# A change to a kernel

A Trainium2 kernel in raw Bass for eight cores. Each change is traced through the code before it is run; then its result is given, and at the end why.

## The inputs

From the reference program:

~~~python
D_MODEL = 1024
BATCH = 1
SEQ = 256
DEPTH = 1
PLE_DIM = 256
MOBA_HEADS = 8
MOBA_HEAD_DIM = 64
MOBA_BLOCK = 256
MOBA_TOPK = 3
MOBA_Q_CHUNK = 32
ROPE_THETA = 500000.0
PARTIAL_ROT = MOBA_HEAD_DIM // 4
MOBA_W = MOBA_HEADS * MOBA_HEAD_DIM
MLA_HEADS = 8
MLA_Q_LORA = 512
MLA_KV_LORA = 256
MLA_NOPE = 64
MLA_ROPE = 32
MLA_V = 64
MLA_QK = MLA_NOPE + MLA_ROPE
MLA_ROPE_THETA = 10000.0
ATTN_Q_BLOCK = 128
PEER_HEADS = 8
PEER_N_KEYS = 128
PEER_N_EXPERTS = PEER_N_KEYS * PEER_N_KEYS
PEER_KEY_DIM = 256
PEER_TOPK = 16
PEER_TOKEN_CHUNK = 128
N_BRANCH = 2
IN_SPLITS = [MOBA_W, 2 * MOBA_W, 3 * MOBA_W, 3 * MOBA_W + MLA_Q_LORA,
             3 * MOBA_W + MLA_Q_LORA + MLA_KV_LORA,
             3 * MOBA_W + MLA_Q_LORA + MLA_KV_LORA + MLA_ROPE,
             3 * MOBA_W + MLA_Q_LORA + MLA_KV_LORA + MLA_ROPE + D_MODEL]
IN_COLS = 3 * MOBA_W + MLA_Q_LORA + MLA_KV_LORA + MLA_ROPE + N_BRANCH * D_MODEL
DEEPNORM_ALPHA = (2.0 * DEPTH) ** 0.25
NEG_INF = -1e30
def setup_inputs(seed: int = 0) -> dict:
    key = jax.random.key(seed)
    ks = jax.random.split(key, 24)
    f32 = jnp.float32
    L, D = DEPTH, D_MODEL
    def nrm(k, shape, scale):
        return jax.random.normal(k, shape, f32) * scale
    return {
        "x": nrm(ks[0], (BATCH, SEQ, D), 1.0),
        "p": nrm(ks[1], (DEPTH, BATCH, SEQ, PLE_DIM), 1.0),
        "w_in": nrm(ks[2], (L, D, IN_COLS), D ** -0.5),
        "b_gates": nrm(ks[3], (L, N_BRANCH, D), 0.02),
        "mla_q_norm": 1.0 + nrm(ks[4], (L, MLA_Q_LORA), 0.02),
        "w_q_up": nrm(ks[5], (L, MLA_Q_LORA, MLA_HEADS * MLA_QK), MLA_Q_LORA ** -0.5),
        "mla_kv_norm": 1.0 + nrm(ks[6], (L, MLA_KV_LORA), 0.02),
        "w_kv_up": nrm(ks[7], (L, MLA_KV_LORA, MLA_HEADS * (MLA_NOPE + MLA_V)), MLA_KV_LORA ** -0.5),
        "w_branch_moba": nrm(ks[8], (L, MOBA_W, D), MOBA_W ** -0.5),
        "w_branch_mla": nrm(ks[9], (L, MLA_HEADS * MLA_V, D), (MLA_HEADS * MLA_V) ** -0.5),
        "w_out": nrm(ks[10], (L, D, D), D ** -0.5 * DEEPNORM_BETA),
        "ln1_g": 1.0 + nrm(ks[11], (L, D), 0.02),
        "ln1_b": nrm(ks[12], (L, D), 0.02),
        "peer_w_q": nrm(ks[13], (L, D, PEER_HEADS * PEER_KEY_DIM), D ** -0.5),
        "peer_sub_keys": nrm(ks[14], (L, PEER_HEADS, 2, PEER_N_KEYS, PEER_KEY_DIM // 2), (PEER_KEY_DIM // 2) ** -0.5),
        "peer_u": nrm(ks[15], (L, PEER_N_EXPERTS, D), D ** -0.5),
        "peer_v": nrm(ks[16], (L, PEER_N_EXPERTS, D), DEEPNORM_BETA),
        "w_ple_proj": nrm(ks[17], (L, PLE_DIM, D), PLE_DIM ** -0.5 * DEEPNORM_BETA),
        "w_ple_gate": nrm(ks[18], (L, D, D), D ** -0.5),
        "b_ple_gate": nrm(ks[19], (L, D), 0.02),
        "ln2_g": 1.0 + nrm(ks[20], (L, D), 0.02),
        "ln2_b": nrm(ks[21], (L, D), 0.02),
    }
def setup_inputs(seed=0):
    import zlib
    import numpy as np
    out = dict(_drawn_inputs(seed))
    spreads = {}
    factors = {'b_gates': 8.0,
     'mla_q_norm': 7.383,
     'mla_kv_norm': 5.68,
     'b_ple_gate': 30.446,
     'ln2_g': 8.792,
     'ln2_b': 8.126}
    for name, (base, spread) in spreads.items():
        noise = np.random.default_rng([zlib.crc32(name.encode()), seed]).standard_normal(out[name].shape)
        drawn = base * np.exp(spread * noise) if base else spread * noise
        out[name] = __import__('jax').numpy.asarray(drawn.astype(out[name].dtype))
    for name, factor in factors.items():
        out[name] = (out[name] * factor).astype(out[name].dtype)
    return out
~~~

## The kernel

This version passes the check below. Parts that the changes do not touch are left out, as marked.

~~~python
from contextlib import ExitStack
import numpy as np
import concourse.bass as bass
from concourse import mybir
CORES = 8
P = 128
D = 1024
T = 256
NT = T // P
KD = D // P
TC = T // CORES
Q = P // TC
DQ = D // Q
KQ = DQ // P
H = 8
DH = 64
ROT = DH // 4
QLORA, KVLORA, ROPE = 512, 256, 32
DQK = DH + ROPE
W = H * DH
Q0, K0, V0, CQ0, CKV0 = 0, W, 2 * W, 3 * W, 3 * W + QLORA
GATE0 = CKV0 + KVLORA + ROPE
CKR = KVLORA + ROPE
KL, KK, KW = QLORA // P, KVLORA // P, W // P
PH, NK, DKH, TK = 8, 128, 128, 16
HP = 2 * PH
HQ = HP // Q
PLE = 256
KP = PLE // P
EXPERTS = NK * NK
GATHERS = PH * TK // Q
WARM, WARM_FROM = 3, 24
SLOTS = 8
LATE = 2
EXPERTS_FROM = (0, TK // 2, TK)
PLE_EARLY = 3
WE = 4
HALVES = 2
HC = DQ // HALVES
PROJ_BANKS = (2, 6)
ROUTE_BANKS = ((4, 5, 6), (0, 1, 3))
ALPHA = 2.0 ** 0.25
LN_EPS, RMS_EPS = 1e-5, 1e-6
NEG = -1e30
LOWEST = -3.0e38
F32 = mybir.dt.float32
U32 = mybir.dt.uint32
ALU = mybir.AluOpType
ACT = mybir.ActivationFunctionType
AX_X = mybir.AxisListType.X
C_ID, C_TOK, C_IOTA, C_POS, C_ROPE = 0, P, P + TC, P + TC + TK, P + TC + TK + 1
ROPE_W = 2 * ROT + 2 * ROPE
OWN = NT
C_QN = C_ROPE + (NT + 1) * ROPE_W
C_KVN = C_QN + KL
C_P = C_KVN + KK
C_COLS = C_P + KP * TC
R_GATE, R_LN1, R_PLE, R_LN2 = 0, 2, 4, 5
ROWS = 7
R_POS, R_SEL = ROWS * DQ, ROWS * DQ + T
ROW_CHUNKS = R_SEL // 512
KB = 1024
class Steps:
    def __init__(self, sem):
        self.sem = sem
        self.n = 0
    def done(self, ins):
        ins.then_inc(self.sem, 1)
        self.n += 1
    def wait(self, eng):
        eng.wait_ge(self.sem, self.n)
def memory(nc):
    m = {}
    base = -(-nc.sbuf_base // 32) * 32
    def put(name, shape, off, dt=F32):
        m[name] = nc.alloc_sbuf_tensor_at(name, shape, dt, offset=base + off)
        return off + -(-int(np.prod(shape[1:])) * 4 // 32) * 32
# ... lines 78 to 95 left out
    put("w_ple_gate", [P, KD, D], d)
    for s in range(SLOTS):
        half = SLOTS // 2
        put(f"uv{s}", [P, 2 * D], (b if s < half else a) + s % half * 2 * D * 4)
    o = put("consts", [P, C_COLS], d + 32 * KB)
# ... lines 101 to 171 left out
WIDE = ("w_k", "w_q", "w_v", "w_cq", "w_gate0", "w_gate1", "w_br", "w_out", "pwq0", "pwq1")
BLOCKS = ("w_ple_gate", "w_ple_proj")
GAP = 1024
PIECES = {"head": 2, "rows4": 1, "consts": 1, "w_k": 2, "w_q": 1, "w_v": 2, "w_cq": 1, "w_kv_up": 1, "w_q_up": 1,
          "w_gate0": 1, "w_gate1": 1, "w_br": 2, "w_out": 4, "subk": 1, "pwq0": 4, "pwq1": 4, "w_ple_gate": KD,
          "w_ple_proj": HALVES * KP}
SIGNALS = (
# ... lines 179 to 187 left out
def rope(nc, dve, dv, src, dst, tmp, table, heads, rot, done):
    half = rot // 2
    cos = table[:, 0:rot].unsqueeze(1).to_broadcast([P, heads, rot])
    sin = table[:, rot:2 * rot].unsqueeze(1).to_broadcast([P, heads, rot])
    a, b = (tmp[:, i, 0:heads * rot].rearrange("p (h d) -> p h d", d=rot) for i in range(2))
    dv.done(nc.vector.tensor_tensor(a, src, cos, ALU.mult))
    dv.done(nc.vector.tensor_tensor(b[:, :, 0:half], src[:, :, half:rot], sin[:, :, 0:half], ALU.mult))
    dv.done(nc.vector.tensor_tensor(b[:, :, half:rot], src[:, :, 0:half], sin[:, :, half:rot], ALU.mult))
    dv.wait(dve)
    done.done(nc.vector.tensor_tensor(dst, a, b, ALU.add))
    done.wait(dve)
def program(nc, io):
# ... lines 200 to 212 left out
    with ExitStack() as ctx:
        ps = [ctx.enter_context(nc.psum_tensor(f"bank{b}", [P, 512], F32)) for b in range(8)]
        s = {n: ctx.enter_context(nc.semaphore(n)) for n in SIGNALS}
        loaded = {n: [ctx.enter_context(nc.semaphore(f"{n}_piece{i}_in")) for i in range(count)] for n, count in PIECES.items()}
        v_in = [ctx.enter_context(nc.semaphore(f"late_v{i}_in")) for i in range(LATE)]
        uv_in = [ctx.enter_context(nc.semaphore(f"uv_slot{i}_in")) for i in range(SLOTS)]
        block = ctx.enter_context(nc.Block())
        def tile(bank, c, a, b):
            return ps[bank][c * TC:(c + 1) * TC, a:b]
        def cut(x, c):
            return x[:, c * TC:(c + 1) * TC]
        def arrived(eng, name, k=0):
            steps = m[name].shape[1] // PIECES[name]
            if k % steps == 0:
                eng.wait_ge(loaded[name][k // steps], 16)
        @block.sync
        def _(sp):
            def load(name, pieces=None):
                steps = m[name].shape[1] // PIECES[name]
                for i in range(PIECES[name]) if pieces is None else pieces:
                    k = slice(i * steps, (i + 1) * steps)
                    sp.dma_start(m[name][:, k], io[name][:, k]).then_inc(loaded[name][i], 16)
# ... lines 235 to 255 left out
        def _(pool):
            def gather(dst, table, index, arrived):
                pool.indirect_dma_start(out=dst, out_offset=None, in_=table, in_offset=bass.IndirectOffsetOnAxis(ap=index, axis=0)
                                        ).then_inc(arrived, 16)
            for g in range(GATHERS - LATE):
                if g in EXPERTS_FROM:
                    pool.wait_ge(s["experts_ready"], EXPERTS_FROM.index(g) + 1)
                if g >= SLOTS:
                    pool.wait_ge(s["values_done"], g - SLOTS + 1)
                else:
                    pool.wait_ge(s["pq_full"], g // (SLOTS // 2) + 1)
                gather(m[f"uv{g % SLOTS}"][:], io["uv"], m["expert"][:, g:g + 1], uv_in[g % SLOTS])
            halves = io["uv"].rearrange("e (w d) -> (e w) d", w=2)
            pool.wait_ge(s["late_experts_ready"], 1)
            for w in range(2):
                for i in range(LATE):
                    g = GATHERS - LATE + i
                    pool.wait_ge(s["values_done"], g - SLOTS + 1)
                    gather(m[f"uv{g % SLOTS}"][:, w * D:(w + 1) * D], halves, m["half_row"][:, w, i:i + 1],
                           (uv_in[g % SLOTS], v_in[i])[w])
            for k in range(PLE_EARLY, KD):
                pool.dma_start(m["w_ple_gate"][:, k], io["w_ple_gate"][:, k]).then_inc(loaded["w_ple_gate"][k], 16)
# ... lines 278 to 280 left out
        def _(pe):
            def all_tokens(name, bank, full):
                cols = m[name].shape[2]
                for k in range(KD):
                    arrived(pe, name, k)
                    for n in range(NT):
                        last = nc.tensor.matmul(ps[bank + n][:, 0:cols], m["xT"][:, k, n * P:(n + 1) * P],
                                                m[name][:, k, :], start=(k == 0), stop=(k == KD - 1))
                last.then_inc(full, 1)
            def quartered(bank, at, cols, stationary, name, first=True, begin=0, steps=None, between=None):
                steps = m[name].shape[1] if steps is None else steps
                for k in range(steps):
                    arrived(pe, name, begin + k)
                    for c in range(Q):
                        last = nc.tensor.matmul(tile(bank, c, at, at + cols), stationary(k),
                                                m[name][:, begin + k, c * cols:(c + 1) * cols],
                                                start=(first and k == 0), stop=(k == steps - 1))
                    if between and k < steps - 1:
                        between(k)
                return last
            def turn(bank, at, x, width=P):
                return nc.tensor.transpose(ps[bank][0:width, at:at + P], x, ident)
# ... lines 303 to 422 left out
            def repeat(c):
                nc.tensor.matmul(ps[(2, 7)[c // 2]][:, c % 2 * DQ:(c % 2 + 1) * DQ], m["select"][:, c].rearrange("p j t -> p (j t)"),
                                 m["h"][:], start=True, stop=True).then_inc(s["hrep_full"], 1)
# ... lines 426 to 447 left out
            def keep_warm(cols):
                nc.tensor.matmul(ps[3][:, 256:256 + cols], ident, m["h_rep"][:, 0:cols], start=True, stop=True)
            for g in range(GATHERS):
# ... lines 451 to 453 left out
                for c in range(Q):
                    last = nc.tensor.matmul(tile(7, c, 0, DQ), m["w_diag"][:, g % WE, :],
                                            m[f"uv{g % SLOTS}"][:, D + c * DQ:D + (c + 1) * DQ],
                                            start=(g == 0), stop=(g == GATHERS - 1))
                last.then_inc(s["values_done"], 1)
# ... lines 459 to 487 left out
            def copy(dst, src):
                return nc.scalar.activation(dst, src, ACT.Copy)
            def spread(i, z, centred, var_part, var_full, std_ready):
                nc.scalar.activation(warm[:, 0:1], ident[:, 0:1], ACT.Sqrt)
                act.wait_ge(centred, 1)
                nc.scalar.activation(m["squared"][:], z, ACT.Square, accum_out=squares[:, i:i + 1]).then_inc(var_part, 1)
                act.wait_ge(var_full, 1)
                nc.scalar.activation(root[:, i:i + 1], ps[0][:, 2:3], ACT.Sqrt, bias=ln_eps).then_inc(std_ready, 1)
# ... lines 496 to 564 left out
                copy(m["pq"][:, two, :].rearrange("p i d -> p (i d)"), ps[pq][:, 0:2 * DKH]).then_inc(s["pq_ready"], 1)
                act.wait_ge(s["pqT_full"], e + 1)
                copy(m["pqT"][:, two, :].rearrange("p i d -> p (i d)"), ps[turned][:, 0:2 * P]).then_inc(s["pqT_ready"], 1)
                act.wait_ge(s["hrep_full"], 2 * e + 2)
                copy(m["h_rep"][:, e * 512:(e + 1) * 512], ps[(2, 7)[e]][:, :]).then_inc(s["hrep_ready"], 1)
            act.wait_ge(s["gate_in"], 1)
            for e in range(2):
                last = nc.scalar.activation(m["ex"][:, e, :], m["best"][:, e, :], ACT.Exp, bias=nbest[:, e:e + 1],
                                            accum_out=total[:, e:e + 1])
            last.then_inc(s["gate_exp"], 1)
            for g in range(GATHERS):
                act.wait_ge(s["dot_ready"], g + 1)
                nc.scalar.activation(m["act_gelu"][:, g:g + 1], m["act"][:, g:g + 1], ACT.Gelu).then_inc(s["gelu_ready"], 1)
            nc.scalar.activation(warm[:, 1:2], ident[:, 0:1], ACT.Sigmoid)
            act.wait_ge(s["rT_full"], 1)
            copy(m["rT"][:, 0, :], ps[1][:, 0:P]).then_inc(s["rT_even"], 1)
            act.wait_ge(s["logits_full"], 1)
            nc.scalar.activation(m["ple"][:], ps[4][:, 0:DQ], ACT.Sigmoid).then_inc(s["ple_sig"], 1)
            nc.scalar.activation(warm[:, 0:1], ident[:, 0:1], ACT.Sqrt)
            for i in range(HALVES):
                half = slice(i * HC, (i + 1) * HC)
                act.wait_ge(s["mean2_part"], i + 1)
                nc.scalar.activation(m["squared"][:, half], m["z2"][:, half], ACT.Square,
                                     accum_out=squares2[:, i:i + 1]).then_inc(s["var2_part"], 1)
            act.wait_ge(s["bias2_ready"], 1)
            act.wait_ge(s["var2_full"], 1)
            nc.scalar.activation(root[:, 1:2], ps[3][:, 0:1], ACT.Sqrt, bias=var_bias).then_inc(s["std2_ready"], 1)
        @block.vector
        def _(dve):
            dv = Steps(s["dve_step"])
            ckv_ready, k_roped, q_roped, qm_roped = (Steps(x) for x in (s["ckv_ready"], s["k_roped"], s["q_roped"], s["qm_roped"]))
            def table(which, rot):
                o = C_ROPE + which * ROPE_W + (0 if rot == ROT else 2 * ROT)
                return m["consts"][:, o:o + 2 * rot]
            def scale_and_shift(i, z, gain, std_ready, out, done):
                dv.done(nc.vector.tensor_tensor(out, z, rows[:, gain, :], ALU.mult))
                dve.wait_ge(std_ready, 1)
                dv.done(nc.vector.reciprocal(root[:, i:i + 1], root[:, i:i + 1]))
                dv.wait(dve)
                nc.vector.scalar_tensor_tensor(out=out, in0=out, scalar=root[:, i:i + 1], in1=rows[:, gain + 1, :],
                                               op0=ALU.mult, op1=ALU.add).then_inc(done, 1)
            nc.vector.memset(rms_eps, RMS_EPS)
            nc.vector.memset(ln_eps, LN_EPS)
            for name in ("qz", "qnz", "qrT"):
                nc.vector.memset(m[name][:], 0.0)
            nc.vector.memset(m["krT"][:], 0.0).then_inc(s["zeroed"], 1)
            arrived(dve, "consts")
            nc.vector.tensor_copy(m["select"][:], ident.rearrange("p (c t) -> p c t", c=Q).unsqueeze(2).to_broadcast([P, Q, Q, TC]))
            nc.vector.tensor_scalar(m["avg"][:].rearrange("p (j t) -> p j t", j=Q), tok.unsqueeze(1).to_broadcast([P, Q, TC]),
                                    1.0 / D, None, ALU.mult)
            dve.wait_ge(s["rows_ready"], ROW_CHUNKS)
            nc.vector.tensor_scalar(m["mask"][:], ps[3 + ROW_CHUNKS][:, R_POS % 512:R_POS % 512 + T],
                                    m["consts"][:, C_POS:C_POS + 1], NEG, ALU.is_gt, ALU.mult).then_inc(s["consts_made"], 1)
            dve.wait_ge(s["ckv_root"], 1)
            dv.done(nc.vector.reciprocal(rs, rs))
            dv.wait(dve)
            for n in range(NT):
                dv.done(nc.vector.tensor_scalar(m["ckv"][:, n, 0:KVLORA], ps[n][:, 0:KVLORA], rs[:, n:n + 1], None, ALU.mult))
                rope(nc, dve, dv, ps[n][:, KVLORA:CKR].unsqueeze(1), m["ckv"][:, n, KVLORA:CKR].unsqueeze(1), m["rope_tmp"],
                     table(n, ROPE), 1, ROPE, ckv_ready)
            for n in range(NT):
                dve.wait_ge(s["k_copied"], n + 1)
                x = m["k"][:, n, :].rearrange("p (h d) -> p h d", d=DH)[:, :, 0:ROT]
                rope(nc, dve, dv, x, x, m["rope_tmp"], table(n, ROT), H, ROT, k_roped)
            dve.wait_ge(s["ckvT_full"], 1)
            nc.vector.tensor_tensor(m["ckvT"][:], ps[0][:, :].rearrange("p (k t) -> p k t", t=T),
                                    m["consts"][:, C_KVN:C_KVN + KK].unsqueeze(2).to_broadcast([P, KK, T]),
                                    ALU.mult).then_inc(s["ckvT_ready"], 1)
            dve.wait_ge(s["q_copied"], 1)
            x = m["q"][:].rearrange("p (h d) -> p h d", d=DH)[:, :, 0:ROT]
            rope(nc, dve, dv, x, x, m["rope_tmp"], table(OWN, ROT), 2, ROT, q_roped)
            dve.wait_ge(s["cq_root"], 1)
            dv.done(nc.vector.reciprocal(cq_rs, cq_rs))
            dve.wait_ge(s["cqT_full"], 1)
            nc.vector.tensor_tensor(m["cqT"][:].rearrange("p (c t) -> p c t", c=Q),
                                    ps[7][:, P:2 * P].rearrange("p (c t) -> p c t", c=Q),
                                    m["consts"][:, C_QN:C_QN + KL].unsqueeze(2).to_broadcast([P, KL, TC]),
                                    ALU.mult).then_inc(s["cqT_ready"], 1)
            dv.wait(dve)
            dve.wait_ge(s["qup_full"], 1)
            qm_roped.done(nc.vector.tensor_scalar(m["qm"][:], ps[7][:, 2 * P:2 * P + 2 * DQK], cq_rs, None, ALU.mult))
            qm_roped.wait(dve)
            x = m["qm"][:, P:2 * DQK].rearrange("p (e d) -> p e d", e=2)
            rope(nc, dve, dv, x, x, m["rope_tmp"], table(OWN, ROPE), 2, ROPE, qm_roped)
            for i in range(4):
                b, e = divmod(i, 2)
                dve.wait_ge(s["scores_full"], b + 1)
                dv.done(nc.vector.tensor_tensor_reduce(
                    out=m["probs"][:, i, :], in0=ps[4 + b][:, e * T:(e + 1) * T], in1=m["mask"][:],
                    scale=(DH ** -0.5, DQK ** -0.5)[b], scalar=LOWEST, op0=ALU.add, op1=ALU.max, accum_out=mx[:, i:i + 1]))
                dv.wait(dve)
                nc.vector.tensor_scalar(nmx[:, i:i + 1], mx[:, i:i + 1], -1.0, None, ALU.mult).then_inc(s["nmax_ready"], 1)
            dve.wait_ge(s["gate_full"], 1)
            nc.vector.tensor_tensor(m["sig"][:, 0, :], ps[2][:, 0:DQ], rows[:, R_GATE, :], ALU.add).then_inc(s["gate_biased"], 1)
            dve.wait_ge(s["probs_ready"], 4)
            dv.done(nc.vector.reciprocal(rden, den))
            dv.wait(dve)
            for b in range(2):
                dve.wait_ge(s["y_full"], b + 1)
                for e in range(2):
                    i = 2 * b + e
                    nc.vector.tensor_scalar(m["y"][:, b, e * DH:(e + 1) * DH], ps[b][:, e * DH:(e + 1) * DH],
                                            rden[:, i:i + 1], None, ALU.mult).then_inc(s["y_ready"], 1)
            dve.wait_ge(s["gate_full"], 2)
            nc.vector.tensor_tensor(m["sig"][:, 1, :], ps[3][:, 0:DQ], rows[:, R_GATE + 1, :], ALU.add).then_inc(s["gate_biased"], 1)
            for b in range(2):
                dve.wait_ge(s["sig_ready"], b + 1)
                dve.wait_ge(s["branch_full"], b + 1)
                dv.done(nc.vector.tensor_tensor(m["sig"][:, b, :], ps[4 + b][:, 0:DQ], m["sig"][:, b, :], ALU.mult))
            dv.wait(dve)
            nc.vector.tensor_tensor(m["z"][:], m["sig"][:, 0, :], m["sig"][:, 1, :], ALU.add).then_inc(s["merged_ready"], 1)
            dve.wait_ge(s["mix_full"], 1)
            nc.vector.scalar_tensor_tensor(out=m["z"][:], in0=m["x_own"][:], scalar=ALPHA, in1=ps[7][:, 0:DQ], op0=ALU.mult,
                                           op1=ALU.add, accum_out=sums[:, 0:1]).then_inc(s["mean_part"], 1)
            dve.wait_ge(s["mean_full"], 1)
            nc.vector.tensor_scalar(m["z"][:], m["z"][:], ps[0][:, 0:1], None, ALU.subtract).then_inc(s["centred"], 1)
            dve.wait_ge(s["centred"], 1)
            scale_and_shift(0, m["z"][:], R_LN1, s["std_ready"], m["h"][:], s["h_ready"])
            def top16(pairs):
                for src, _, vals, _ in pairs:
                    dv.done(nc.vector.max(vals[:, 0:8], src))
                dv.wait(dve)
                for src, rest, vals, idx in pairs:
                    dv.done(nc.vector.match_replace(rest, vals[:, 0:8], src, LOWEST))
                    dv.done(nc.vector.max_index(idx[:, 0:8], vals[:, 0:8], src))
                dv.wait(dve)
                for _, rest, vals, _ in pairs:
                    dv.done(nc.vector.max(vals[:, 8:16], rest))
                dv.wait(dve)
                for _, rest, vals, idx in pairs:
                    dv.done(nc.vector.max_index(idx[:, 8:16], vals[:, 8:16], rest))
                dv.wait(dve)
            def name_experts(e, lo, hi):
                n, these = hi - lo, slice(lo, hi)
                dv.done(nc.vector.tensor_scalar(m["bab"][:, e, 0, these], m["bpos"][:, e, these], 4, None, ALU.logical_shift_right))
                dv.done(nc.vector.tensor_scalar(m["bab"][:, e, 1, these], m["bpos"][:, e, these], TK - 1, None, ALU.bitwise_and))
                dv.wait(dve)
                dv.done(nc.vector.tensor_copy(m["babf"][:, e, :, these], m["bab"][:, e, :, these]))
                dv.wait(dve)
                grid = [P, 2, n, TK]
                eq = m["eq"][:, e, 0:2 * n, :].rearrange("p (s k) a -> p s k a", s=2)
                dv.done(nc.vector.tensor_tensor(eq, m["babf"][:, e, :, these].unsqueeze(3).to_broadcast(grid),
                                                iota16.unsqueeze(1).unsqueeze(1).to_broadcast(grid), ALU.is_equal))
                dv.wait(dve)
                dv.done(nc.vector.tensor_tensor(eq, eq, m["topf"][:, 2 * e:2 * e + 2, :].unsqueeze(2).to_broadcast(grid), ALU.mult))
                dv.wait(dve)
                dv.done(nc.vector.tensor_reduce(m["key"][:, e, :, these], eq, AX_X, ALU.add))
                dv.wait(dve)
                nc.vector.scalar_tensor_tensor(out=m["expert"][:, e * TK + lo:e * TK + hi], in0=m["key"][:, e, 0, these],
                                               scalar=float(NK), in1=m["key"][:, e, 1, these], op0=ALU.mult,
                                               op1=ALU.add).then_inc(s["experts_ready"], 1)
            for e in range(2):
                dve.wait_ge(s["sims_full"], e + 1)
                two = slice(2 * e, 2 * e + 2)
                top16([(ps[ROUTE_BANKS[e][2]][:, i * NK:(i + 1) * NK], m["sims2"][:, 2 * e + i, :], m["topv"][:, 2 * e + i, :],
                        m["topi"][:, 2 * e + i, :]) for i in range(2)])
                dv.done(nc.vector.tensor_copy(m["topf"][:, two, :], m["topi"][:, two, :]))
                grid = [P, TK, TK]
                dv.done(nc.vector.tensor_tensor(m["cand"][:, e, :].rearrange("p (a b) -> p a b", a=TK),
                                                m["topv"][:, 2 * e, :].unsqueeze(2).to_broadcast(grid),
                                                m["topv"][:, 2 * e + 1, :].unsqueeze(1).to_broadcast(grid), ALU.add))
                dv.wait(dve)
                cand, cand2, best, bpos = m["cand"][:, e, :], m["cand2"][:, e, :], m["best"][:, e, :], m["bpos"][:, e, :]
                if e == 0:
                    for lo in (0, TK // 2):
                        these = slice(lo, lo + TK // 2)
                        dv.done(nc.vector.max(best[:, these], cand2 if lo else cand))
                        dv.wait(dve)
                        dv.done(nc.vector.max_index(bpos[:, these], best[:, these], cand2 if lo else cand))
                        dv.wait(dve)
                        name_experts(e, lo, lo + TK // 2)
                        if lo == 0:
                            dv.done(nc.vector.match_replace(cand2, best[:, these], cand, LOWEST))
                            dv.wait(dve)
                else:
                    top16([(cand, cand2, best, bpos)])
                    name_experts(e, 0, TK)
            last = slice(TK - LATE, TK)
            dv.done(nc.vector.scalar_tensor_tensor(out=m["expert_last"][:], in0=m["key"][:, 1, 0, last], scalar=float(NK),
                                                   in1=m["key"][:, 1, 1, last], op0=ALU.mult, op1=ALU.add))
            dv.wait(dve)
            dv.done(nc.vector.tensor_scalar(m["half_row"][:, 0, :], m["expert_last"][:], 2.0, None, ALU.mult))
            nc.vector.tensor_scalar(m["half_row"][:, 1, :], m["expert_last"][:], 2.0, 1.0, ALU.mult,
                                    ALU.add).then_inc(s["late_experts_ready"], 1)
            nc.vector.tensor_scalar(nbest, m["best"][:, :, 0], -1.0, None, ALU.mult).then_inc(s["gate_in"], 1)
            dve.wait_ge(s["gate_exp"], 1)
            dv.done(nc.vector.reciprocal(inverse, total))
            dv.wait(dve)
            for e in range(2):
                dv.done(nc.vector.tensor_scalar(m["gates"][:, e * TK:(e + 1) * TK], m["ex"][:, e, :], inverse[:, e:e + 1],
                                                None, ALU.mult))
            dv.wait(dve)
            def diagonal(g):
                dve.wait_ge(s["gelu_ready"], g + 1)
                if g >= WE:
                    dve.wait_ge(s["values_done"], g - WE + 1)
                nc.vector.tensor_scalar(m["w_diag"][:, g % WE, :], tok, m["act_gelu"][:, g:g + 1], m["gates"][:, g:g + 1],
                                        ALU.mult, ALU.mult).then_inc(s["diag_ready"], 1)
            dve.wait_ge(s["hrep_ready"], 2)
            for g in range(GATHERS):
                dve.wait_ge(uv_in[g % SLOTS], 16 * (g // SLOTS + 1))
                u = m[f"uv{g % SLOTS}"][:, 0:D]
                nc.vector.scalar_tensor_tensor(out=u, in0=u, scalar=1.0, in1=m["h_rep"][:], op0=ALU.mult, op1=ALU.mult,
                                               accum_out=m["act"][:, g:g + 1]).then_inc(s["dot_ready"], 1)
                if g:
                    diagonal(g - 1)
            diagonal(GATHERS - 1)
            dve.wait_ge(s["values_done"], GATHERS)
            nc.vector.scalar_tensor_tensor(out=m["r"][:], in0=m["h"][:], scalar=ALPHA, in1=ps[7][:, 0:DQ],
                                           op0=ALU.mult, op1=ALU.add).then_inc(s["r_ready"], 1)
            dve.wait_ge(s["rT_full"], 2)
            nc.vector.tensor_copy(m["rT"][:, 1, :], ps[5][:, 0:P]).then_inc(s["rT_odd"], 1)
            dve.wait_ge(s["ple_sig"], 1)
            dve.wait_ge(s["r_ready"], 1)
            for i in range(HALVES):
                half = slice(i * HC, (i + 1) * HC)
                dve.wait_ge(s["proj_full"], i + 1)
                dv.done(nc.vector.tensor_tensor(m["z2"][:, half], m["ple"][:, half], ps[PROJ_BANKS[i]][:, 0:HC], ALU.mult))
                dv.wait(dve)
                nc.vector.scalar_tensor_tensor(out=m["z2"][:, half], in0=m["z2"][:, half], scalar=1.0, in1=m["r"][:, half],
                                               op0=ALU.mult, op1=ALU.add, accum_out=sums2[:, i:i + 1]).then_inc(s["mean2_part"], 1)
            dve.wait_ge(s["mean2_full"], 1)
            dv.done(nc.vector.tensor_scalar(mean_neg, ps[0][:, 0:1], -1.0, None, ALU.mult))
            dv.wait(dve)
            nc.vector.scalar_tensor_tensor(out=var_bias, in0=ps[0][:, 0:1], scalar=mean_neg, in1=ln_eps, op0=ALU.mult,
                                           op1=ALU.add).then_inc(s["bias2_ready"], 1)
            dve.wait_ge(s["mean2_part"], HALVES)
            dv.done(nc.vector.scalar_tensor_tensor(out=m["y_out"][:], in0=m["z2"][:], scalar=ps[0][:, 0:1], in1=rows[:, R_LN2, :],
                                                   op0=ALU.subtract, op1=ALU.mult))
            dve.wait_ge(s["std2_ready"], 1)
            dv.done(nc.vector.reciprocal(root[:, 1:2], root[:, 1:2]))
            dv.wait(dve)
            nc.vector.scalar_tensor_tensor(out=m["y_out"][:], in0=m["y_out"][:], scalar=root[:, 1:2], in1=rows[:, R_LN2 + 1, :],
                                           op0=ALU.mult, op1=ALU.add).then_inc(s["out_ready"], 1)
def token_order(core):
    return np.roll(np.arange(T), -core * TC)
def constants(core):
    c = np.zeros((P, C_P), np.float32)
    c[:, C_ID:C_ID + P] = np.eye(P, dtype=np.float32)
    order = token_order(core)
    own = np.tile(order[:TC], Q)
    c[:, C_POS] = own
    c[:, C_TOK:C_TOK + TC] = np.tile(np.eye(TC, dtype=np.float32), (Q, 1))
    c[:, C_IOTA:C_IOTA + TK] = np.arange(TK)
    for n, pos in enumerate([order[:P], order[P:], own]):
        o = C_ROPE + n * ROPE_W
        for rot, theta in ((ROT, 500000.0), (ROPE, 10000.0)):
            inv = np.power(np.float32(theta), -np.arange(0, rot, 2, dtype=np.float32) / np.float32(rot))
            ang = pos.astype(np.float32)[:, None] * inv[None, :].astype(np.float32)
            cos, sin = np.cos(ang), np.sin(ang)
            c[:, o:o + 2 * rot] = np.concatenate([cos, cos, -sin, sin], axis=1)
            o += 2 * rot
    return c
def kernel(**inputs):
    import concourse.bacc as bacc
    from concourse.bass_utils import run_bass_kernel_spmd
    i = {k: np.asarray(v) for k, v in inputs.items()}
    def tall(w):
        return w.reshape(-1, P, w.shape[1]).transpose(1, 0, 2)
    x, w_in = i["x"][0], i["w_in"][0]
    q_up = i["w_q_up"][0].reshape(QLORA, Q, 2, DQK)
    q_up = np.concatenate([q_up[..., :DH].reshape(QLORA, Q, 2 * DH), q_up[..., DH:].reshape(QLORA, Q, 2 * ROPE)], axis=2)
    kv_up = i["w_kv_up"][0].reshape(KVLORA, H, 2, DH).transpose(0, 2, 1, 3)
    pwq = tall(i["peer_w_q"][0]).reshape(P, KD, Q, 2, 2 * DKH)
    ple_proj = tall(i["w_ple_proj"][0]).reshape(P, KP, Q, HALVES, HC).transpose(0, 3, 1, 2, 4)
    row = [i["b_gates"][0][0], i["b_gates"][0][1]] + [i[n][0] for n in ("ln1_g", "ln1_b", "b_ple_gate", "ln2_g", "ln2_b")]
    shared = {
        "w_k": tall(w_in[:, K0:K0 + W]),
        "w_q": tall(w_in[:, Q0:Q0 + W]),
        "w_cq": tall(w_in[:, CQ0:CQ0 + QLORA]),
        "w_v": tall(w_in[:, V0:V0 + W]),
        "w_gate0": tall(w_in[:, GATE0:GATE0 + D]),
        "w_gate1": tall(w_in[:, GATE0 + D:GATE0 + 2 * D]),
        "w_q_up": tall(q_up.reshape(QLORA, H * DQK)),
        "w_kv_up": tall(kv_up.reshape(KVLORA, 2 * W)),
        "w_br": np.concatenate([tall(i["w_branch_moba"][0]), tall(i["w_branch_mla"][0])], axis=1),
        "w_out": tall(i["w_out"][0]),
        "pwq0": pwq[:, :, :, 0].reshape(P, KD, D),
        "pwq1": pwq[:, :, :, 1].reshape(P, KD, D),
        "subk": i["peer_sub_keys"][0].reshape(HP, NK, DKH).transpose(2, 0, 1),
        "w_ple_proj": ple_proj.reshape(P, HALVES * KP, Q * HC),
        "w_ple_gate": tall(i["w_ple_gate"][0]),
        "uv": np.concatenate([i["peer_u"][0], i["peer_v"][0]], axis=1),
    }
    rows = np.stack(row).reshape(ROWS, Q, DQ).transpose(1, 0, 2).reshape(Q, ROWS * DQ)
    groups = np.repeat(np.eye(Q, dtype=np.float32), TC, axis=1)
    norms = [i["mla_q_norm"][0].reshape(KL, P).T, i["mla_kv_norm"][0].reshape(KK, P).T]
    wide = {n: shared[n].shape for n in WIDE}
    for n in WIDE:
        shared[n] = np.pad(shared[n].reshape(P, -1), ((0, 0), (0, GAP)))
    for n in BLOCKS:
        shared[n] = shared[n].transpose(1, 0, 2)
    shared = {n: np.ascontiguousarray(a) for n, a in shared.items()}
    feeds = []
    for core in range(CORES):
        t = slice(core * TC, (core + 1) * TC)
        const = constants(core)
        const[:, C_QN:C_P] = np.concatenate(norms, axis=1)
        own = {"head": np.concatenate([tall(x[token_order(core)].T), tall(w_in[:, CKV0:CKV0 + CKR])], axis=2),
               "consts": np.concatenate([const, tall(i["p"][0, 0][t].T).reshape(P, KP * TC)], axis=1),
               "rows4": np.concatenate([rows, np.tile(token_order(core).astype(np.float32), (Q, 1)), groups], axis=1)}
        feeds.append({f"{n}_dram": np.ascontiguousarray(a) for n, a in {**shared, **own}.items()})
    nc = bacc.Bacc("TRN2", target_bir_lowering=False, num_devices=1)
    io = {}
    for name, a in feeds[0].items():
        short, shape = name[:-len("_dram")], a.shape
        if short in wide:
            shape = wide[short]
        ap = nc.dram_tensor(name, a.shape, mybir.dt.from_np(a.dtype), kind="ExternalInput").ap()
        if short in wide:
            ap = ap[:, 0:shape[1] * shape[2]].rearrange("p (k d) -> p k d", k=shape[1])
        if short in BLOCKS:
            ap = ap.rearrange("k p d -> p k d")
        io[short] = ap
    io["out"] = nc.dram_tensor("out_dram", (P, DQ), F32, kind="ExternalOutput").ap()
    program(nc, io)
    r = run_bass_kernel_spmd(nc, feeds, core_ids=list(range(CORES)))
    out = np.stack([r.results[c]["out_dram"] for c in range(CORES)])
    return np.ascontiguousarray(out.reshape(CORES, Q, TC, DQ).transpose(0, 2, 1, 3)).reshape(1, T, D)
~~~

## The check

Each version is built for the chip and then run in the instruction-level simulator with its race detector on. The run must end, and the outputs must be finite and agree with the reference within bounds. A version can fail by a data race, a semaphore race, a deadlock, NaN or inf, wrong values, a read of memory that it has not written, or a refusal by the build. The simulator fills memory that was never written with NaN and refuses most reads of bytes that still belong to an earlier tile.

## Change 1, to the kernel above

~~~diff
--- before.py
+++ after.py
@@ -762,11 +762,13 @@
                                         ALU.mult, ALU.mult).then_inc(s["diag_ready"], 1)
             dve.wait_ge(s["hrep_ready"], 2)
             for g in range(GATHERS):
+                if g >= SLOTS:
+                    diagonal(g - 1)
                 dve.wait_ge(uv_in[g % SLOTS], 16 * (g // SLOTS + 1))
                 u = m[f"uv{g % SLOTS}"][:, 0:D]
                 nc.vector.scalar_tensor_tensor(out=u, in0=u, scalar=1.0, in1=m["h_rep"][:], op0=ALU.mult, op1=ALU.mult,
                                                accum_out=m["act"][:, g:g + 1]).then_inc(s["dot_ready"], 1)
-                if g:
+                if 0 < g < SLOTS - 1:
                     diagonal(g - 1)
             diagonal(GATHERS - 1)
             dve.wait_ge(s["values_done"], GATHERS)
~~~

### Trace

1. The diff has one file region, in the vector block's expert loop.
   - Added, ahead of the `uv_in` wait: `if g >= SLOTS: diagonal(g - 1)`. It touches `w_diag`, `act_gelu`, `gates`, and the semaphores `gelu_ready`, `values_done`, `diag_ready`.
   - Changed, after the dot product: `if g:` becomes `if 0 < g < SLOTS - 1:`.
   - The closing `diagonal(GATHERS - 1)` is kept.

2. Constants: TC = 256/8 = 32, Q = 128/32 = 4, GATHERS = 8*16/4 = 32, SLOTS = 8, WE = 4, LATE = 2.

3. Does hoisting the diagonal block the loop? Take g = 8.
   - `diagonal(7)` waits `gelu_ready` >= 8. That needs the dot of gather 7, issued in the previous trip, and the scalar engine's eighth Gelu.
   - It also waits `values_done` >= 4, so product 3 on PE. Product 3 uses diagonal 3, written at trip 4.
   - Nothing here needs dot 8, so the hoist itself closes no cycle.

4. Which diagonals are issued?
   - g = 0: neither condition holds.
   - g = 1 to 6: the second condition holds, giving diagonals 0 to 5.
   - g = 7: `g >= SLOTS` is 7 >= 8, false; `0 < g < SLOTS - 1` is 7 < 7, false. Nothing is issued.
   - g = 8: diagonal 7. g = 9: diagonal 8. g = 31: diagonal 30.
   - After the loop: diagonal 31.
   
   Diagonal 6 is issued nowhere. The old code made it at g = 7. The vector engine now makes 6 + 24 + 1 = 31 increments of `diag_ready`, where there were 32.

5. What does the tensor engine expect? Its loop runs `for g in range(GATHERS)` and makes `last.then_inc(s["values_done"], 1)` once in each trip. The lines between the loop head and the matmuls are left out. `diag_ready` is incremented once per diagonal, and each product reads `m["w_diag"][:, g % WE, :]`; the matching per-trip level would be g + 1. That level is inferred from this pairing, not printed.

6. Counts under that level.
   - g = 5: level 6 is reached by diagonal 5.
   - g = 6: level 7 is reached by diagonal 7. The product reads slot 6 % 4 = 2, last written by diagonal 2. Its values are finite but belong to another expert.
   - g = 7: level 8 needs diagonal 8, which waits `values_done` >= 5 and `gelu_ready` >= 9. Dot 8 needs gather 8, which waits `values_done` >= 1. All are reachable.
   - g = 20: level 21 comes from diagonal 21, which waits `values_done` >= 18; products 0 to 17 are done, so it is reachable.
   - g = 30: level 31 comes from diagonal 31, which waits `values_done` >= 28 and is reachable.
   - g = 31: level 32 has no increment left. The tensor engine stays there, and `values_done` stays at 31.

7. Who waits on that product? The vector engine follows with `dve.wait_ge(s["values_done"], GATHERS)`, level 32. It then never writes `r`, `r_ready` stays 0, and the tail with `rT_full`, `logits_full` and the output does not proceed.

8. Could a race be met before the stall?
   - Slot reuse: diagonal g + 4 waits `values_done` >= g + 1, so product g has finished reading the slot. For slot 2, diagonal 10 waits level 7, which is product 6. Ordered.
   - Product 7 reads slot 3 after level 8, past diagonal 7. Ordered.
   - Gather 14 overwrites `uv6` after `values_done` >= 7. Product 6 began after diagonal 7, whose wait on `gelu_ready` >= 8 follows dot 6 through `dot_ready`. Ordered.
   - `diag_ready` is raised only from the vector queue, which the Trainium skill's PSUM page calls strict FIFO, so no rival increment meets a level.

9. Operands: `diagonal` is unchanged, the memory it uses is unchanged, and no new tile or PSUM bank appears. Slot 2 was written by diagonal 2, so product 6 reads no unwritten bytes.

10. Weighing: the missing diagonal 6 leaves `diag_ready` one short on every schedule. Wrong values in product 6 are computed but never reach the output, because the last product and the vector engine's level 32 wait stay unmet. The forecast is a hang. Should the unprinted wait be weaker than g + 1, the reused slot 2 would still give wrong values, which is the lesser possibility.

Verdict before the run: it deadlocks (chance of passing: 2 in 100).

### Result

The version deadlocked.

~~~text
DeadlockException: Deadlock detected!
simulate(): machine quiescent with 15 timeline(s) still parked — deadlock:
  Core 0: PE is stuck at I-1040 (EventSemaphore, just before kernel.py:455): diag_ready (Sem189) is 31 and must be >= 32. Everything found on this core that adds to it has run; DVE I-1671 (TensorScalarPtr, kernel.py:761) is the last in program order.
  Core 0: PL is stuck at I-1710 (EventSemaphore, just after kernel.py:279): barrier_Pool_Activation_PE_DVE_SP_gather (Sem96) is 0 and must be >= 4. ACT I-1701 (Drain, just after kernel.py:591) would add 1, but comes 9 instructions after I-1291, where ACT is stuck; 3 more instructions would add to it
~~~

## Trying a fix

Steps 4 and 6 found it: `if 0 < g < SLOTS - 1:` drops diagonal 6 at g = 7, so DVE adds 31 to `diag_ready`. The message shows PE at I-1040 with Sem189 at 31, needing 32. Raising the bound to `SLOTS` restores that diagonal.

~~~diff
--- before.py
+++ after.py
@@ -769,5 +769,5 @@
                 nc.vector.scalar_tensor_tensor(out=u, in0=u, scalar=1.0, in1=m["h_rep"][:], op0=ALU.mult, op1=ALU.mult,
                                                accum_out=m["act"][:, g:g + 1]).then_inc(s["dot_ready"], 1)
-                if 0 < g < SLOTS - 1:
+                if 0 < g < SLOTS:
                     diagonal(g - 1)
             diagonal(GATHERS - 1)
~~~

Trips 1 to 7 now make diagonals 0 to 6, trips 8 to 31 make 7 to 30, and the closing call makes 31: 32 increments in order, none doubled. Diagonal 6 waits for `gelu_ready` 7 and `values_done` 3, both supplied by earlier work. The hoisted diagonals still need only the previous dot product. Slot and gather reuse keep their waits, so a second fault hidden by the stall is unlikely. Chance of passing: 96 in 100.

The patched version passed the check.

The pass confirms that the restored diagonal 6 was the shortfall; the patched version was not run on a chip. The patch cures the fault, brings back only the two waits that diagonal 6 had in the kernel before change 1, and keeps the hoist from trip 8. Widening the other guard to `g >= SLOTS - 1` would also restore it, ahead of dot 7. In the forecast, "still need only the previous dot product" is false: at trip g they also wait for `values_done` >= g - 4.

## Why change 1 failed

A wait for a count is met only if the program's increments add up to at least that count. Before the change `if g:` covered diagonals 0 to 30 and the closing call made 31, so one condition could leave no gap. A chip would be harmed: the shortfall is in the program's own counts, and the Trainium skill's page on debugging hangs names an unsatisfiable set of semaphore waits as a cause.

The trace in hindsight. The forecast was right. Step 4 decided it, by running both conditions at trip 7. Steps 5 and 6 rested on a left-out line for the tensor engine's level g + 1; the message bears out the last level, while the earlier ones remain inferred. That also settles the doubt in step 10 about a weaker wait, as far as the last product goes. The stale read of slot 2 by product 6, which step 6 names, has no place in the patched version, where diagonal 6 is written at trip 7.

To carry over. When a call in a loop is split between two guarded places, list the index each guard issues around the switch-over trip, and compare the total of increments with the last level that the consumer awaits.
